# A change to a kernel

A Trainium2 kernel in raw Bass. Each change is traced through the code before it is run; then its result is given, and at the end why.

## The inputs

From the reference program:

~~~python
D_MODEL = 1024
BATCH = 1
SEQ = 256
DEPTH = 1
SSM_WIDTH = D_MODEL // 2
SSM_GROUP = 16
SSM_GROUPS = SSM_WIDTH // SSM_GROUP
SSM_STATE = 64
DT_MIN = 1e-3
DT_MAX = 1e-1
ATTN_HEADS = 8
HEAD_DIM = 64
ATTN_WIDTH = ATTN_HEADS * HEAD_DIM
MOBA_BLOCK = 256
MOBA_TOPK = 3
Q_CHUNK = 64
ROPE_THETA = 500000.0
ROT_DIM = HEAD_DIM // 4
IN_WIDTH = SSM_WIDTH + 3 * ATTN_WIDTH + 2 * D_MODEL
N_EXPERTS = 32
TOP_K = 4
D_FF = D_MODEL
SWIGLU_LIMIT = 7.0
SWIGLU_ALPHA = 1.702
EXPERT_ROWS = 256
RMS_EPS = 1e-5
kernel_name = 'hybrid_s5_moba_moe_block'
_drawn_inputs = setup_inputs
def setup_inputs(seed: int = 0) -> dict:
    key = jax.random.key(seed)
    ks = jax.random.split(key, 32)
    f32 = jnp.float32
    L, D, G, P, C = DEPTH, D_MODEL, SSM_GROUPS, SSM_STATE, SSM_GROUP
    def nrm(k, shape, scale):
        return jax.random.normal(k, shape, f32) * scale
    u01 = jax.random.uniform(ks[8], (L, G), f32)
    return {
        'x': nrm(ks[0], (BATCH, SEQ, D), 1.0),
        'c': nrm(ks[1], (BATCH, D), 1.0),
        'w_ada': nrm(ks[2], (L, D, 6 * D), D ** -0.5),
        'b_ada': nrm(ks[3], (L, 6 * D), 0.01),
        'g_mix': 1.0 + nrm(ks[4], (L, D), 0.01),
        'w_in': nrm(ks[5], (L, D, IN_WIDTH), D ** -0.5),
        'ssm_a_re': -0.5 + nrm(ks[6], (L, G, P), 0.01),
        'ssm_a_im': math.pi * jnp.arange(P, dtype=f32) + nrm(ks[7], (L, G, P), 0.01),
        'ssm_log_dt': math.log(DT_MIN) + u01 * (math.log(DT_MAX) - math.log(DT_MIN)),
        'ssm_b_re': nrm(ks[9], (L, G, P, C), (2 * C) ** -0.5),
        'ssm_b_im': nrm(ks[10], (L, G, P, C), (2 * C) ** -0.5),
        'ssm_c_re': nrm(ks[11], (L, G, C, P), (2 * P) ** -0.5),
        'ssm_c_im': nrm(ks[12], (L, G, C, P), (2 * P) ** -0.5),
        'ssm_d': nrm(ks[13], (L, SSM_WIDTH), 1.0),
        'w_glu': nrm(ks[14], (L, SSM_WIDTH, 2 * D), SSM_WIDTH ** -0.5),
        'w_attn_o': nrm(ks[15], (L, ATTN_WIDTH, D), ATTN_WIDTH ** -0.5),
        'w_out': nrm(ks[16], (L, D, D), D ** -0.5),
        'g_ffn': 1.0 + nrm(ks[17], (L, D), 0.01),
        'w_router': nrm(ks[18], (L, D, N_EXPERTS), D ** -0.5),
        'b_router': nrm(ks[19], (L, N_EXPERTS), 0.01),
        'w_gu': nrm(ks[20], (L, N_EXPERTS, D, 2 * D_FF), D ** -0.5),
        'b_gu': nrm(ks[21], (L, N_EXPERTS, 2 * D_FF), 0.01),
        'w_down': nrm(ks[22], (L, N_EXPERTS, D_FF, D), D_FF ** -0.5),
        'b_down': nrm(ks[23], (L, N_EXPERTS, D), 0.01),
        'g_final': 1.0 + nrm(ks[24], (D,), 0.01),
    }
def setup_inputs(seed=0):
    import zlib
    import numpy as np
    out = dict(_drawn_inputs(seed))
    spreads = {}
    factors = {'g_mix': 6.193,
     'ssm_a_re': 64.0,
     'ssm_log_dt': 20.947,
     'ssm_b_re': 22.472,
     'ssm_b_im': 32.195,
     'ssm_c_re': 25.152,
     'ssm_c_im': 22.018,
     'b_gu': 40.565,
     'b_down': 56.534,
     'g_final': 33.396,
     'ssm_a_im': 5.989,
     'g_ffn': 6.719,
     'b_router': 6.316}
    for name, (base, spread) in spreads.items():
        noise = np.random.default_rng([zlib.crc32(name.encode()), seed]).standard_normal(out[name].shape)
        drawn = base * np.exp(spread * noise) if base else spread * noise
        out[name] = jnp.asarray(drawn.astype(out[name].dtype))
    for name, factor in factors.items():
        out[name] = (out[name] * factor).astype(out[name].dtype)
    return out
~~~

## The kernel

This version passes the check below. Parts that the changes do not touch are left out, as marked.

~~~python
from contextlib import ExitStack
import numpy as np
import concourse.bass as bass
from concourse import mybir
F32 = mybir.dt.float32
I32 = mybir.dt.int32
ALU = mybir.AluOpType
ACT = mybir.ActivationFunctionType
AX = mybir.AxisListType
P = 128
D = 1024
T = 256
TT = T // P
KD = D // P
W = D // 2
# ... lines 16 to 20 left out
CAP = 64
# ... lines 22 to 37 left out
R_C, R_GMIX, R_D, R_ADA, R_WIDE, R_GFFN, R_ALL = 0, 8, 16, 20, 36, 68, 76
RUN = 4
H_COLS, H_SSM, H_ALL = P, P + R_ALL, 2 * P
# ... lines 41 to 60 left out
def head_layout(c, g_mix, ssm_d, b_ada, g_ffn, a_re, a_im, log_dt):
# ... lines 62 to 64 left out
    for at, v in ((R_C, c[0]), (R_GMIX, g_mix[0]), (R_D, ssm_d[0]), (R_ADA, b_ada[0, 0:2 * D])):
        cols[:, at:at + v.shape[0] // P] = v.reshape(-1, P).T
    wide = np.concatenate([b_ada[0, 2 * D:6 * D], g_ffn[0]]).reshape(-1, P, RUN)
# ... lines 68 to 71 left out
def first_layout(w_ada):
    w = w_ada[0, :, 0:2 * D].reshape(KD // 2, 2, P, 2, 2, RUN, P)
# ... lines 74 to 83 left out
def build(nc, x, w_ada, w_in, w_glu, w_attn_o, w_out, w_router, b_router, w_gu, b_gu, w_down, b_down, g_final,
# ... lines 85 to 91 left out
    x_tok = sb("x_tok", [P, TT, D])
    xn_tok = sb("xn_tok", [P, TT, D])
    hT = sb("hT", [P, KD, T])
    cst = sb("cst", [P, C_BIAS + D])
# ... lines 96 to 103 left out
    ident, cols = head[:, 0:P], head[:, H_COLS:H_COLS + R_ALL]
# ... lines 105 to 122 left out
    gaT = xn_tok[:, :, :].rearrange("p i d -> p (i d)").rearrange("p (m t) -> p m t", m=KD)
# ... lines 124 to 126 left out
    gate_mix, gate_ffn = gates[:, 0:D], gates[:, D:D + D // 2]
    tmp = sb("tmp", [P, 2, 512])
# ... lines 129 to 147 left out
    def down_pair(ap, g):
        return ap.rearrange("p (n q) -> p q n", q=4)[:, 2 * g:2 * g + 2, :]
    def rows_of(ap):
        return ap.rearrange("p (q n) -> p q n", q=2)
    def odd_last(ap):
        return ap.rearrange("p (m b) -> p b m", b=RUN)
    def halves(ap):
        return ap.rearrange("p (b m) -> p b m", b=RUN)
    def stored(k):
        return slice(P * (2 * (k % RUN) + k // RUN), P * (2 * (k % RUN) + k // RUN) + P)
    def b_sum(r):
        return tmp[:, r, 0:T].rearrange("p (s c) -> p s c", s=ST)
    b_in = kT.rearrange("p m t -> p (m t)")[:, 0:512].rearrange("p (r s c) -> p r s c", r=2, s=ST)
    work = gbT.rearrange("p m t -> p (m t)")[:, 0:10 * ST].rearrange("p (j s) -> p j s", s=ST)
    sprm = sb("sprm", [P, 5, ST])
    def state(j):
        return sprm[:, j, :] if j < 5 else work[:, j - 5, :]
    blk = z.rearrange("p b r n -> p (b r n)")
    Bblk = blk[:, 0:1024].rearrange("p (r s q c) -> p r s q c", r=2, s=ST, q=2)
    wide = 2048
    phases_at, mixer_at = (zone[:, 4 * wide * j:4 * wide * j + 4 * wide] for j in range(2))
    merged_at = phases_at[:, 2 * wide:3 * wide]
    xpart = zone[:, 16384:19456].bitcast(BF16).rearrange("p (c i d) -> p c i d", c=3, i=TT)
    hg = gates[:, 1536:2048].rearrange("p (f s) -> p f s", f=KD)
# ... lines 172 to 178 stand in the diff
    pick = ptmp[:, 0:TT * CAP // 2].bitcast(BF16).rearrange("p (i s) -> p i s", i=TT)
    hotb = ptmp[:, CAP:2 * CAP]
# ... lines 181 to 187 stand in the diff
    wr = probs[:, 0:256].rearrange("p (k e) -> p k e", k=KD)
    rt = probs[:, 256:640].rearrange("p (j i e) -> p j i e", j=6, i=TT)
    lg = probs[:, 640:704].rearrange("p (i e) -> p i e", i=TT)
    brt = probs[:, 704:736]
    shift_row = lg[0:1, 0, :]
    top = probs[:, 736:752].rearrange("p (i n) -> p i n", i=TT)
    rs = probs[:, 752:760].rearrange("p (i n) -> p i n", i=TT)
    chunk = probs[:, 760:768]
    hot = sb("hot", [P, 3, 48])
    posI = sb("posI", [P, TT, COLS])
    slotI = sb("slotI", [P, COLS])
    itab = sb("itab", [1, 48], I32)
# ... lines 200 to 205 stand in the diff
    w_used = sem("w_used")
    last_gu_in, last_dn_in, early_dn_in = sem("last_gu_in"), sem("last_dn_in"), sem("early_dn_in")
    last_scaled, last_out = sem("last_scaled"), sem("last_out")
    shift_set = sem("shift_set")
    names = """x_in const_in head_in late_in gfin_in out_stored ones_set cond_set sprm_sb Bblk_set
        BT_up BT_sb c_set phases modrow_sb modT_up mod1_sb sq1 xn1 xT_up
        hD_sb hA_sb proj_sb bu_up scanned xs_set xs_read rotated turned_up turned_sb sc_up negmax expd probs
        probsT_up probsT_sb o_up o_sb mod2_sb row_up row_sb y_skip gelu sig_ga sig_gb sigb_set ya_set
        yb_used merged out_up x1 sq2 xn2 x2T_up h2_sb logit_up top_set ex_set sel_set pos_up pos_sb pos_half rT_up
        rT_sb extra_set cum_up hot_set item_up item_sb hotb_set pick_set hg_up hg_sb gated sig_set
        act_set y_sb pw_up pw_sb pwT_set actT_up actT_sb comb_up comb_add sq3 fin_out
        curve_set angle_set pick_half hg_half up_c gate_s xh_set xr_set xm_set rstd_set
        x_split scale1_set turn turned row_max sqsum2 lnD lnA lnP
        cond_half ada_used Bsum_set mask_set phase_hi scale2_set hgl_up hgl_sb sums_set""".split()
    S = {n: sem(n) for n in names}
    def linker(eng, s):
        count = [0]
        def link(ins):
            count[0] += 1
            ins.then_inc(s, 1)
            eng.wait_ge(s, count[0])
        return link
    def square(eng, link, n, own):
        a, b = ecos[:, own, n // 2:n // 2 + 1], esin[:, own, n // 2:n // 2 + 1]
# ... lines 230 to 263 left out
    PRE = len(order)
    use_order = several("first", 0, 1, 2, 3) + several("in", 0) + several("first", 4, 5, 6, 7) + several("in", 2, 1, *range(3, 16))
    use_order += several("ao", 0, 1) + several("glu", 0, 1, 2, 3) + several("out", 0, 1, 2, 3)
    done = {o: n + 1 for n, o in enumerate(use_order)}
    USED = len(use_order)
    def source(kind, n):
        if kind == "first":
            return first_in[n].rearrange("p (k n) -> p k n", k=2)
        if kind == "ada":
            return ada[:, n % KD:n % KD + 1, 2 * D * (1 + n // KD):2 * D * (2 + n // KD)]
        if kind == "in":
            return win[:, 4 * (n % 2):4 * (n % 2) + 4, W * (n // 2):W * (n // 2) + W]
        if kind == "ao":
            return wao[:, :, W * n:W * n + W]
        if kind == "glu":
            j = (0, 2, 1, 3)[n]
            return glu[:, :, W * j:W * j + W]
        return wo[:, 2 * n:2 * n + 2, :]
    PROJ_BANK = (0, 2, 0, 2, 0, 0, 0, 4)
    TURN_BANK = (2, 0)
    MOD_BANK = {1: 6, 2: 2}
    LAST_BANK = (6, 0)
    GU_PIECES, DN_PIECES = 4, 2
    PASS = GU_PIECES + DN_PIECES
# ... lines 288 to 294 stand in the diff
        return ring[:, at_slot(n), :]
    def four(n):
        return ring[:, n:n + 4, :].rearrange("p s n -> p (s n)")
    gu_slots = [mixer_at, four(0), phases_at, four(8)]
    dn_slots = [four(4)[:, 2 * SLOT * j:2 * SLOT * j + 2 * SLOT] for j in range(2)]
    def gu_slot(par, j):
        return gu_slots[2 * par + j // 2].rearrange("p (k n) -> p k n", k=RUN)[:, 2 * (j % 2):2 * (j % 2) + 2, :]
    def dn_slot(j):
        return dn_slots[j].rearrange("p (k n) -> p k n", k=4)
    def slot(n, k):
        return held(n).rearrange("p (k n) -> p k n", k=k)
    with nc.Block() as block:
        @block.sync
        def _(sp):
            sp.dma_start(head[:, :], head_in[:, :]).then_inc(S["head_in"], 16)
            sp.dma_start(x_tok[:, :, :], x[0].rearrange("(i p) d -> p i d", p=P)).then_inc(S["x_in"], 16)
            def wait_free(n):
                if n >= SLOTS:
                    kind, number = order[n - SLOTS]
                    if kind == "ada":
                        sp.wait_ge(S["ada_used"], number + 1)
                    else:
                        sp.wait_ge(w_used, done[kind, number])
            def load_piece(n):
# ... lines 319 to 321 left out
                sp.dma_start(slot(n, src.shape[1]), src).then_inc(arrived[n % SLOTS], 16)
            def gu_rows(e):
                return w_gu[0, bass.ds(e, 1)].rearrange("e (a p b) n -> p (e a) b n", p=P, b=RUN)
            def dn_rows(e):
                return w_down[0, bass.ds(e, 1)].rearrange("e (h p q) n -> p (e h) q n", h=2, p=P)
            def load_gu(e, par, a):
                sp.dma_start(gu_slots[2 * par + a].rearrange("p (k n) -> p k n", k=RUN), gu_rows(e)[:, a]).then_inc(gu_in[GU_PIECES * par + 2 * a], 16)
            def fine_gu(e, par, j):
                b = 2 * (j % 2)
                sp.dma_start(gu_slot(par, j), gu_rows(e)[:, j // 2, b:b + 2]).then_inc(gu_in[GU_PIECES * par + j], 16)
            def load_dn(e, j):
                sp.dma_start(dn_slot(j), dn_rows(e)[:, j]).then_inc(dn_in[j], 16)
            def gu_row(e, par, j, b, s):
                k = 2 * (j % 2) + b
                sp.dma_start(gu_slot(par, j)[:, b:b + 1, :], gu_rows(e)[:, j // 2, k:k + 1]).then_inc(s, 16)
            def dn_two(e, j, b, s):
                sp.dma_start(dn_slot(j)[:, 2 * b:2 * b + 2, :], dn_rows(e)[:, j, 2 * b:2 * b + 2]).then_inc(s, 16)
            def half_gu(e, j, b):
                gu_row(e, e, j, b, gu_in[GU_PIECES * e + j])
            def half_dn(j, b):
                dn_two(0, j, b, dn_in[j])
            for n in range(place["in", 3] + 1):
                load_piece(n)
            sp.dma_start(cst[:, 0:C_ALL], const[:, :]).then_inc(S["const_in"], 16)
            sp.dma_start(b_in.rearrange("p r s c -> p (r s c)"), b_laid[:, :]).then_inc(S["const_in"], 16)
            sp.dma_start(CT.rearrange("p r m n -> p (r m n)"), c_laid[:, :]).then_inc(S["const_in"], 16)
            for n in range(place["in", 3] + 1, place["glu", 0]):
                load_piece(n)
            sp.wait_ge(S["sc_up"], HEADS // 2)
            half_gu(0, 0, 0)
            for n in range(place["glu", 0], place["ada", 8]):
                load_piece(n)
            sp.wait_ge(S["xs_read"], KW)
            half_gu(0, 1, 0), half_gu(0, 1, 1)
            for n in range(place["ada", 8], place["out", 0]):
                load_piece(n)
            sp.wait_ge(w_used, done["ao", 1])
            half_gu(0, 0, 1)
            for n in range(place["out", 0], PRE):
                load_piece(n)
            for j in range(4):
                wait_free(PRE + j)
                half_gu(0, 2 + j // 2, j % 2)
            for j in range(4):
                wait_free(PRE + 4 + j)
                half_dn(j // 2, j % 2)
            sp.wait_ge(S["merged"], 2)
            half_gu(1, 0, 0), half_gu(1, 0, 1), half_gu(1, 1, 1)
            for j in range(4):
                wait_free(PRE + 8 + j)
                half_gu(1, 2 + j // 2, j % 2)
# ... lines 373 to 380 stand in the diff
                    load_gu(e, par, a)
            def next_dn(i, e, part=range(DN_PIECES)):
                for j in part:
                    sp.wait_ge(w_used, i * PASS + (USED - PASS + GU_PIECES + j + 1))
                    load_dn(e, j)
            def next_fine_gu(e, par, part=range(GU_PIECES)):
                for j in part:
                    sp.wait_ge(w_used, e * PASS + (USED - 2 * PASS + j + 1))
# ... lines 389 to 401 stand in the diff
                next_dn(2 * q, 2 * q)
            with sp.Fori(AHEAD, HALF_AHEAD) as q:
                next_gu(2 * q, 2 * q, 0, (0,))
                next_dn(2 * q - 1, 2 * q - 1)
                next_gu(2 * q, 2 * q, 0, (1,))
                next_gu(2 * q + 1, 2 * q + 1, 1, (0,))
                next_dn(2 * q, 2 * q)
                next_gu(2 * q + 1, 2 * q + 1, 1, (1,))
            with sp.Fori(HALF_AHEAD, COARSE // 2) as q:
                next_dn(2 * q - 1, 2 * q - 1)
                next_gu(2 * q, 2 * q, 0)
                next_dn(2 * q, 2 * q)
                next_gu(2 * q + 1, 2 * q + 1, 1)
            next_dn(COARSE - 1, COARSE - 1)
            next_gu(COARSE, COARSE, 0)
            next_dn(COARSE, COARSE)
            for e in range(COARSE + 1, EXPERTS - 1):
                next_fine_gu(e, e % 2)
                next_dn(e, e)
            z = EXPERTS - 1
            next_fine_gu(z, 1, (0, 1, 2))
            sp.wait_ge(w_used, z * PASS + (USED - 2 * PASS + GU_PIECES))
            gu_row(z, 1, 3, 0, gu_in[GU_PIECES + 3]), gu_row(z, 1, 3, 1, last_gu_in)
            next_dn(z, z, (0,))
            sp.wait_ge(w_used, z * PASS + (USED - PASS + GU_PIECES + DN_PIECES))
            dn_two(z, 1, 0, dn_in[1]), dn_two(z, 1, 1, last_dn_in)
            sp.wait_ge(S["item_sb"], 5)
            count = sp.value_load(icnt[0:1, 0:1], min_val=EXPERTS, max_val=ITEMS)
            with sp.If(count > EXPERTS):
                with sp.Fori(EXPERTS // 2, (ITEMS + 1) // 2) as q:
                    for par in range(2):
                        with sp.If(2 * q + par < count):
                            e = sp.value_load(itab[0:1, bass.ds(2 * q + par, 1)], min_val=0, max_val=EXPERTS - 1)
                            next_gu(2 * q + par, e, par)
                            next_dn(2 * q + par, e)
            for i, h in ((0, 0), (0, 1), (1, 0)):
                own = slice(W * h, W * h + W)
                sp.wait_ge(S["fin_out"], 2 * i + h + 1)
                sp.dma_start(out[0, P * i:P * i + P, own], x_tok[:, i, own]).then_inc(S["out_stored"], 16)
            sp.wait_ge(S["out_stored"], 32 * TT)
        @block.tensor
        def _(pe):
# ... lines 444 to 448 left out
            def warm(n):
                for _ in range(n):
                    mm(ps[:, 7, 0:P], ident, ident, start=True, stop=True, skip_group_check=True)
# ... lines 452 to 454 left out
            def first_products(a):
# ... lines 456 to 462 left out
                last.then_inc(w_used, 1)
            def first_columns(half):
                pe.wait_ge(S["modrow_sb"], half + 1)
                for cb in range(2):
                    last = nc.tensor.transpose(ps[:, 5 + half, P * cb:P * cb + P], first_row[half][:, P * cb:P * cb + P], ident)
                last.then_inc(S["modT_up"], 1)
            def x_columns(ks):
                for k in ks:
                    for i in range(TT):
                        last = nc.tensor.transpose(xT_bank(k)[:, P * i:P * i + P], xn_tok[:, i, P * k:P * k + P], ident)
# ... lines 473 to 484 left out
            def proj(g, h, part=(0, 1, 2, 3), ms=(0, 1, 2, 3)):
# ... lines 486 to 513 left out
                if part[-1] == 3 and ms[-1] == 3:
                    last.then_inc(w_used, 1)
# ... lines 516 to 541 left out
            def b_columns():
                pe.wait_ge(S["mod1_sb"], 2)
                for r in range(2):
                    pe.wait_ge(S["Bblk_set"], 2 * r + 2)
                    for m in range(KW):
                        last = nc.tensor.transpose(ps[:, 6 + r, P * m:P * m + P],
                                                   Bblk[:, r, 4 * m:4 * m + 4].rearrange("p s q c -> p (s q c)"), ident)
                last.then_inc(S["BT_up"], 1)
            def turned_columns(n):
                pe.wait_ge(S["proj_sb"], 2 + n)
                pe.wait_ge(S["rotated"], n + 1)
                for m in range(KW):
                    for i in range(TT):
                        c0 = (m % 2) * T + P * i
                        last = nc.tensor.transpose(ps[:, TURN_BANK[n] + m // 2, c0:c0 + P], (q_tok, k_tok)[n][:, i, P * m:P * m + P], ident)
# ... lines 557 to 574 left out
            def probs_columns(p):
                pe.wait_ge(S["probs"], 4 * p + 4)
                for h in range(2):
                    for j in range(3):
                        last = nc.tensor.transpose(ps[:, HEAD_BANK[h], P * j:P * j + P], prob[:, h, P * j:P * j + P], ident)
# ... lines 580 to 631 left out
            def modulation_columns(n):
                pe.wait_ge(S["modrow_sb"], 2 + n)
                for cb in range(4):
                    last = nc.tensor.transpose(ps[:, MOD_BANK[n], P * cb:P * cb + P], modrow.rearrange("p (n b) -> p b n", b=RUN)[:, cb, :], ident)
                last.then_inc(S["modT_up"], 1)
            def gate_row(n):
                pe.wait_ge(S["mod2_sb"], n + 1)
                for k in range(KD):
                    t = (GT1, GT2)[n] + k
                    rows, bank = (slice(0, P), 6 + k // 4) if n == 0 else (slice(CAP * (k // 4), CAP * (k // 4) + CAP), 7)
                    own = ps[rows, bank, :].rearrange("p (n b) -> p b n", b=RUN)[:, k % RUN]
                    last = mm(own, mod[:, t:t + 1].to_broadcast([P, rows.stop - rows.start]), ident, start=True, stop=True, skip_group_check=True)
                last.then_inc(S["row_up"], 1)
            for n in range(2):
# ... lines 646 to 655 left out
                last.then_inc(w_used, 1)
# ... lines 657 to 659 left out
            for n, b in enumerate((4, 6, 0, 2)):
# ... lines 661 to 673 left out
                last.then_inc(w_used, 1)
# ... lines 675 to 677 left out
            def fill(n):
                mm(ps[:, 7, 0:n], ident, cst[:, 0:n], start=True, stop=True, skip_group_check=True)
# ... lines 680 to 685 left out
            def router_columns(i, ks):
                for k in ks:
                    last = nc.tensor.transpose(x2T_bank(i, k), wide_order(x_tok[:, i, :])[:, k // RUN, k % RUN, :], ident)
                last.then_inc(S["x2T_up"], 1)
            def router(i, ks):
# ... lines 691 to 695 left out
                if ks[-1] == KD - 1:
                    last.then_inc(S["logit_up"], 1)
            def router_shift():
# ... lines 699 to 702 left out
                last.then_inc(S["logit_up"], 1)
            def router_shift_rows():
                pe.wait_ge(shift_set, 1)
                mm(ps[:, 3, 2 * EXPERTS:3 * EXPERTS], ones[0:1, :], shift_row, start=True, stop=True,
                   skip_group_check=True).then_inc(S["logit_up"], 1)
# ... lines 708 to 732 left out
            for h in range(2):
                for n in range(4):
# ... lines 735 to 755 left out
                    if h == 1:
                        last.then_inc(w_used, 1)
# ... lines 758 to 781 left out
            for f in range(KD):
                last = mm(ps[:, 2 + f // 4, CAP * (f % 4):CAP * (f % 4) + CAP], xn_tok[:, 1, stored(f)], pick32,
# ... lines 784 to 799 left out
            def further_items():
                own = slice(3 * EXPERTS, P)
                pe.wait_ge(S["pos_sb"], 2)
                for j, src in enumerate((rt[:, 1], rt[:, 2])):
                    for i in range(TT):
                        last = mm(ps[own, 3, T * j + P * i:T * j + P * i + P], src[:, i, :], ident, start=True, stop=True,
# ... lines 806 to 816 left out
                for i in range(TT):
                    for a in (0, CAP):
                        t = P * i + a
                        mm(ps[a:a + CAP, 4, 16 * i:16 * i + OVER], rowT[:, 0, t:t + CAP], hot[own, 0, EXPERTS:ITEMS], start=True, stop=False,
                           skip_group_check=True)
                        mm(ps[a:a + CAP, 4, 16 * i:16 * i + OVER], ones[own, 0:CAP], hot[own, 1, EXPERTS:ITEMS], start=False, stop=True,
                           skip_group_check=True)
                mm(ps[:, 4, 2 * CAP:2 * CAP + OVER], ones[own, :], hot[own, 1, EXPERTS:ITEMS], start=True, stop=True, skip_group_check=True)
                mm(ps[0:1, 6, 8:8 + ITEMS], cst[:, C_E:C_E + 1], hot[:, 0, 0:ITEMS], start=True, stop=True,
                   skip_group_check=True).then_inc(S["item_up"], 1)
            def positions(i, first):
                if first:
                    pe.wait_ge(S["rT_sb"], 1)
                else:
                    pe.wait_ge(S["pw_sb"], i)
                for h in range(2):
                    last = mm(ps[CAP * h:CAP * h + CAP, 5, :], hotb[3 * EXPERTS:P, :], brow[3 * EXPERTS:P, 0:2 * T],
                              start=True, stop=True, skip_group_check=True)
                last.then_inc(S["pw_up"], 1)
            def combine(i, t):
                if t == 0:
                    pe.wait_ge(S["y_sb"], i)
                    pe.wait_ge(S["pwT_set"], i)
                for h in range(2):
# ... lines 841 to 849 stand in the diff
                if first:
                    pe.wait_ge(S["hgl_sb"], 1)
                else:
                    pe.wait_ge(S["hotb_set"], i + 1)
                    gate_up_biases()
                    pe.wait_ge(S["hg_sb"], i + 1)
                for j in range(GU_PIECES):
                    if first and j == 1:
                        expert_counts()
                    if first and j == 2:
                        pe.wait_ge(S["hg_sb"], 1)
                    if first and j == 3:
                        further_items()
                    pe.wait_ge(gu_in[GU_PIECES * par + j], odd if j % 2 else turn * 16 + 16)
                    w = gu_slot(par, j)
                    for kk in range(2):
                        if last_expert and j == GU_PIECES - 1 and kk == 1:
                            pe.wait_ge(last_gu_in, 16)
                        for b in range(2):
                            for h in range(2):
                                last = mm(ps[CAP * h:CAP * h + CAP, b, :], hg[:, 2 * j + kk, :],
                                          w[:, kk, D * b + 512 * h:D * b + 512 * h + 512],
                                          start=False, stop=(j == GU_PIECES - 1 and kk == 1), skip_group_check=True)
                    last.then_inc(w_used, 1)
                    if j == 1 and not first:
                        combine(i, 0)
# ... lines 876 to 882 stand in the diff
                        pe.wait_ge(S["x_split"], TT)
                    gather()
                if first:
                    pe.wait_ge(S["rT_sb"], 1)
                else:
                    pe.wait_ge(S["y_sb"], i)
                own = slice(2 * EXPERTS, 3 * EXPERTS)
                for h in range(2):
                    last = mm(ps[CAP * h:CAP * h + CAP, 3, :], hotb[own, :], brow[own, 512 * h:512 * h + 512],
                              start=True, stop=False, skip_group_check=True)
                if first:
                    last.then_inc(S["comb_up"], 2 * TT)
                positions(i, first)
# ... lines 896 to 913 stand in the diff
                            last = mm(ps[CAP * h:CAP * h + CAP, 3, :], actT[:, q, j, :], row[:, 512 * h:512 * h + 512],
                                      start=False, stop=(j == DN_PIECES - 1 and q == 3), skip_group_check=True)
                    last.then_inc(w_used, 1)
            item(0, 0, 1, first=True, odd=32)
            gate_row(1)
# ... lines 919 to 926 stand in the diff
            count = pe.value_load(icnt[0:1, 0:1], min_val=EXPERTS, max_val=ITEMS)
            for e in range(COARSE + 1, EXPERTS):
                item(e, e % 2, (e + 1) // 2 + 1 - e % 2, last_expert=(e == EXPERTS - 1), odd=FINE_GU + 16 * ((e - COARSE + 1) // 2))
            with pe.If(count > EXPERTS):
                pe.wait_ge(S["pick_set"], EXPERTS + 1)
                gather()
                with pe.Fori(EXPERTS // 2, (ITEMS + 1) // 2) as q:
                    for par in range(2):
                        with pe.If(2 * q + par < count):
                            item(2 * q + par, par, q + 1)
                pe.wait_ge(S["hg_sb"], count + 1)
                spread_final()
            pe.wait_ge(S["y_sb"], count)
            pe.wait_ge(S["pwT_set"], count)
            pe.wait_ge(S["comb_add"], count * 4)
            for t in range(TT):
                for h in range(2):
                    half = slice(CAP * h, CAP * h + CAP)
                    mm(ps[:, LAST_BANK[t] + h, :], pickwT[half, P * t:P * t + P], ysb[half, :], start=True, stop=True).then_inc(S["comb_up"], 1)
        @block.scalar
        def _(act):
            link = linker(act, S["lnA"])
            act.wait_ge(S["lnD"], 1)
            link(nc.scalar.activation(stat[:, 1, :], stat[:, 3, :], ACT.Exp))
# ... lines 951 to 962 left out
            nc.scalar.activation(stat[:, 1, :], stat[:, 0, :], ACT.Sqrt, bias=stat[:, 3, 0:1], scale=1.0 / D).then_inc(S["sq1"], 1)
            def first_row_copy(half):
                act.wait_ge(w_used, done["first", 4 * half + 3])
# ... lines 966 to 977 left out
            def projected(g, dst):
                b = PROJ_BANK[g]
                act.wait_ge(w_used, done["in", 2 * g + 1])
# ... lines 981 to 1026 left out
            for j in range(2):
                act.dma_start(brow[EXPERTS * j:EXPERTS * j + EXPERTS, :], b_gu[0, :, D * j:D * j + D]).then_inc(S["late_in"], 16)
# ... lines 1029 to 1039 left out
            def sigmoid_b(h):
                act.wait_ge(w_used, done["glu", 2 * h + 1])
# ... lines 1042 to 1048 left out
            nc.scalar.copy(gate_mix, ps[:, 6:8, :].rearrange("p b n -> p (b n)")).then_inc(S["row_sb"], 1)
# ... lines 1050 to 1054 left out
            nc.scalar.activation(stat[:, 1, 0:1], stat[:, 0, 0:1], ACT.Sqrt, bias=stat[:, 3, 0:1], scale=1.0 / D).then_inc(S["sq2"], 1)
# ... lines 1056 to 1060 left out
            nc.scalar.copy(xpart[:, 1, 0], xn_tok[:, 0, :]).then_inc(S["xm_set"], 1)
# ... lines 1062 to 1064 left out
            nc.scalar.activation(mx[:, 0, 2:3], mx[:, 0, 0:1], ACT.Identity, bias=stat[:, 3, 0:1], scale=1.0 / D).then_inc(S["sqsum2"], 1)
# ... lines 1066 to 1072 left out
            nc.scalar.activation(stat[:, 1, 1:2], mx[:, 0, 1:2], ACT.Sqrt, bias=mx[:, 0, 2:3], scale=1.0 / D).then_inc(S["sq2"], 1)
            act.wait_ge(S["rstd_set"], 2)
            nc.scalar.activation(halves(xn_tok[:, 1, :]), odd_last(x_tok[:, 1, :]), ACT.Copy, scale=stat[:, 2, 1:2]).then_inc(S["sq2"], 1)
            act.wait_ge(S["sq2"], 3)
            nc.scalar.copy(xpart[:, 0, 1], xn_tok[:, 1, :]).then_inc(S["xh_set"], 1)
# ... lines 1078 to 1081 left out
            nc.scalar.copy(xpart[:, 1, 1], xn_tok[:, 1, :]).then_inc(S["xm_set"], 1)
# ... lines 1083 to 1087 left out
            def item(i, first=False):
                for g in range(2):
                    pair = slice(2 * P * g, 2 * P * g + 2 * P)
                    act.wait_ge(S["gated"], i * 2 + (g + 1))
                    nc.scalar.activation(sig[:, pair], gate[:, pair], ACT.Sigmoid, scale=ALPHA).then_inc(S["sig_set"], 1)
                for j in range(2):
                    act.wait_ge(S["actT_up"], i * 2 + (j + 1))
                    nc.scalar.copy(actT[:, 2 * j:2 * j + 2].rearrange("p j h s -> p (j h s)"),
                                   ps[:, j, 0:T]).then_inc(S["actT_sb"], 1)
                act.wait_ge(S["pw_up"], i + 1)
                if first:
                    act.wait_ge(S["x_split"], TT)
                else:
                    act.wait_ge(S["pwT_set"], i)
                nc.scalar.copy(poswt, ps[:, 5, :]).then_inc(S["pw_sb"], 1)
            item(0, first=True)
            act.wait_ge(S["row_up"], 4)
            nc.scalar.copy(gate_ffn, ps[:, 7, :]).then_inc(S["row_sb"], 1)
            with act.Fori(1, EXPERTS) as i:
                item(i)
            act.wait_ge(S["item_sb"], 5)
            count = act.value_load(icnt[0:1, 0:1], min_val=EXPERTS, max_val=ITEMS)
            with act.If(count > EXPERTS):
                with act.Fori(EXPERTS, ITEMS) as i:
                    with act.If(i < count):
                        item(i)
            nc.scalar.activation(stat[:, 1, :], stat[:, 3, :], ACT.Sqrt).then_inc(S["sq3"], 1)
            act.wait_ge(S["sq3"], 1)
            for i in range(TT):
                act.wait_ge(S["comb_add"], count * 4 + (2 * i + 2))
                nc.scalar.activation(late[:, D * i:D * i + D], x_tok[:, i, :], ACT.Square, accum_out=mx[:, i, 0:1]).then_inc(S["sqsum2"], 1)
                act.wait_ge(S["sqsum2"], 4 + i + 1)
                nc.scalar.activation(stat[:, 1, i:i + 1], mx[:, i, 0:1], ACT.Sqrt, bias=stat[:, 3, 0:1], scale=1.0 / D).then_inc(S["sq3"], 1)
            act.wait_ge(last_scaled, 2)
            nc.scalar.activation(x_tok[:, 1, W:D], ysb, ACT.Copy, scale=stat[:, 2, 1:2]).then_inc(last_out, 1)
            act.wait_ge(last_out, 1)
            act.dma_start(out[0, P:T, W:D], x_tok[:, 1, W:D]).then_inc(S["out_stored"], 16)
        @block.gpsimd
        def _(pool):
# ... lines 1127 to 1140 left out
            pool.wait_ge(w_used, done["first", 7])
            nc.gpsimd.tensor_copy(identb, ident).then_inc(S["mask_set"], 1)
# ... lines 1143 to 1160 left out
        def _(dve):
# ... lines 1162 to 1200 left out
            def normalized():
                dve.wait_ge(S["sq1"], 1)
                link(V.reciprocal(stat[:, 2, :], stat[:, 1, :]))
                for i in range(TT):
                    V.tensor_scalar(xn_tok[:, i, :], x_tok[:, i, :], stat[:, 2, i:i + 1], None, ALU.mult).then_inc(S["xn1"], 1)
# ... lines 1206 to 1230 left out
            def level(n):
                square(V, link, n, LOW)
                double(V, link, n, LOW, (tmp[:, 0], tmp[:, 1]) if n < T // 2 else (ptmp, probs))
# ... lines 1234 to 1239 left out
            double(V, link, 8, LOW, (tmp[:, 0], tmp[:, 1]))
# ... lines 1241 to 1245 left out
            double(V, link, T // 4, LOW, (tmp[:, 0], tmp[:, 1]))
# ... lines 1247 to 1249 left out
            t0, t1 = (tmp[:, j, T:2 * T].rearrange("p (s c) -> p s c", s=ST) for j in range(2))
# ... lines 1251 to 1255 left out
            def rotary(n):
                heads = (q_tok, k_tok)[n].rearrange("p i (h d) -> p i h d", d=HD)[:, :, :, 0:2 * HALF]
                t = tmp[:, 0, 0:TT * HEADS * 2 * HALF].rearrange("p (i h e) -> p i h e", i=TT, h=HEADS)
# ... lines 1259 to 1273 left out
            def recurrence(j):
# ... lines 1275 to 1277 left out
                t0, t1 = (tmp[:, r, :].rearrange("p (s t) -> p s t", s=2) for r in range(2))
# ... lines 1279 to 1322 left out
            def ada_part(a):
# ... lines 1324 to 1328 left out
                elif a == KD:
                    dve.wait_ge(w_used, done["in", 15])
# ... lines 1331 to 1347 left out
            def attended(h):
                dve.wait_ge(S["sig_gb"], 1)
                dve.wait_ge(w_used, done["ao", h])
# ... lines 1351 to 1377 left out
            dve.wait_ge(S["logit_up"], 1)
# ... lines 1379 to 1384 left out
            def add_rows_of(i, n, width, banks):
                part = slice(n, n + width)
                scr = xn_tok[:, i, part]
                link(V.tensor_tensor(scr, banks, gate_mix[:, part], ALU.mult))
# ... lines 1389 to 1394 left out
            def chosen(i):
                dve.wait_ge(S["logit_up"], i + 3)
# ... lines 1397 to 1418 left out
            add_rows_of(0, 0, D, ps[:, 4:6, :].rearrange("p b n -> p (b n)"))
            dve.wait_ge(S["logit_up"], 2)
# ... lines 1421 to 1429 left out
            V.scalar_tensor_tensor(halves(xn_tok[:, 0, :]), odd_last(x_tok[:, 0, :]), stat[:, 2, 0:1], halves(xpart[:, 0, 0]),
# ... lines 1431 to 1434 left out
            V.tensor_tensor(xpart[:, 2, 0], xn_tok[:, 0, :], xpart[:, 1, 0], ALU.subtract).then_inc(S["x_split"], 1)
            dve.wait_ge(w_used, USED)
# ... lines 1437 to 1460 left out
            V.tensor_tensor(xn_tok[:, 1, :], xn_tok[:, 1, :], xpart[:, 0, 1], ALU.subtract).then_inc(S["xr_set"], 1)
# ... lines 1462 to 1475 left out
            V.tensor_tensor(xpart[:, 2, 1], xn_tok[:, 1, :], xpart[:, 1, 1], ALU.subtract).then_inc(S["x_split"], 1)
# ... lines 1477 to 1501 left out
                                       ALU.is_equal, ALU.mult).then_inc(S["pwT_set"], 1)
            def scaled_rows(i):
                dve.wait_ge(w_used, i * PASS + USED)
                V.tensor_tensor(ysb, ps[:, 3, :], gate_ffn, ALU.mult).then_inc(S["y_sb"], 1)
            def add_rows(i, t, bank=6):
                for h in range(2):
                    dve.wait_ge(S["comb_up"], i * 4 + (2 * t + h + 1))
                    V.tensor_tensor(x_tok[:, t, 512 * h:512 * h + 512], x_tok[:, t, 512 * h:512 * h + 512], ps[:, bank + h, :],
                                    ALU.add).then_inc(S["comb_add"], 1)
            def item(i, first=False, last_expert=False):
                dve.wait_ge(S["hg_up"], i + 1)
                choose(i + 1)
                if not first:
                    weights_of(i - 1, i)
                    scaled_rows(i)
                    dve.wait_ge(S["comb_add"], i * 4)
                    add_rows(i, 0)
                dve.wait_ge(w_used, i * PASS + (USED + GU_PIECES))
                pair = [slice(2 * P * g, 2 * P * g + 2 * P) for g in range(2)]
                for g in range(2):
                    V.tensor_scalar(rows_of(gate[:, pair[g]]), down_pair(ps[:, 0, :], g), LIMIT, None, ALU.min).then_inc(S["gated"], 1)
                for g in range(2):
                    V.tensor_scalar(rows_of(up[:, pair[g]]), down_pair(ps[:, 1, :], g), LIMIT, -LIMIT, ALU.min, ALU.max).then_inc(S["up_c"], 1)
                    dve.wait_ge(S["sig_set"], i * 2 + (g + 1))
# ... lines 1526 to 1532 stand in the diff
                    add_rows(i, 1)
                if not last_expert:
                    modulated(i + 2)
                dve.wait_ge(S["actT_up"], i * 2 + 2)
                expert_of(i + 1)
            item(0, first=True)
            dve.wait_ge(S["item_up"], 1)
            V.tensor_copy(posI[:, :, EXPERTS:ITEMS], ps[:, 4, 0:TT * 16].rearrange("p (i n) -> p i n", i=TT)[:, :, 0:OVER]).then_inc(S["item_sb"], 1)
            V.tensor_copy(slotI[:, 0:EXPERTS], cst[:, C_SL:C_SL + 1].to_broadcast([P, EXPERTS])).then_inc(S["item_sb"], 1)
            V.tensor_scalar(slotI[:, EXPERTS:ITEMS], ps[:, 4, 2 * CAP:2 * CAP + OVER], -1.0, cst[:, C_SL:C_SL + 1], ALU.mult, ALU.add).then_inc(S["item_sb"], 1)
            V.tensor_copy(itab[:, 0:ITEMS], ps[0:1, 6, 8:8 + ITEMS]).then_inc(S["item_sb"], 1)
            V.tensor_scalar(icnt[:, 0:1], ps[0:1, 6, 2:3], float(EXPERTS), None, ALU.add).then_inc(S["item_sb"], 1)
            dve.wait_ge(S["item_sb"], 5)
            dve.wait_ge(S["row_sb"], 2)
            with dve.Fori(1, EXPERTS - 1) as i:
                item(i)
            item(EXPERTS - 1, last_expert=True)
            count = dve.value_load(icnt[0:1, 0:1], min_val=EXPERTS, max_val=ITEMS)
            with dve.If(count > EXPERTS):
                modulated(EXPERTS + 1)
                with dve.Fori(EXPERTS, ITEMS) as i:
                    with dve.If(i < count):
                        item(i)
            weights_of(count - 1, count)
# ... lines 1557 to 1560 left out
            V.tensor_tensor(ysb, x_tok[:, 1, W:D], gfin[1], ALU.mult).then_inc(last_scaled, 1)
# ... lines 1562 to 1572 left out
def kernel(**inputs):
# ... lines 1574 to 1583 left out
    out = nc.dram_tensor("out_0", (1, T, D), F32, kind="ExternalOutput").ap()
# ... lines 1585 to 1587 left out
~~~

## The check

Each version is built for the chip and then run in the instruction-level simulator with its race detector on. The run must end, and the outputs must be finite and agree with the reference within bounds. A version can fail by a data race, a semaphore race, a deadlock, NaN or inf, wrong values, a read of memory that it has not written, or a refusal by the build. The simulator fills memory that was never written with NaN and refuses most reads of bytes that still belong to an earlier tile.

## Change 1, to the kernel above

~~~diff
--- before.py
+++ after.py
@@ -172,7 +172,7 @@
     modrow = gates[:, 1536:2048]
     ada_sum = {1: merged_at, 2: hT.rearrange("p k t -> p (k t)")}
     late = hT.rearrange("p k t -> p (k t)")
-    gate, up, sig, act_ = (late[:, 512 * j:512 * j + 512] for j in range(4))
+    gate, up = (late[:, 512 * j:512 * j + 512] for j in range(2))
     squares = tmp.rearrange("p r n -> p (r n)")
     actT = tmp[:, 0, :].rearrange("p (j h s) -> p j h s", j=4, h=2)
     ysb = tmp[:, 1, :]
@@ -181,7 +181,7 @@
     pick32 = ptmp[:, 2 * CAP:3 * CAP]
     wr2 = ptmp[:, 256:512].rearrange("p (k e) -> p k e", k=KD)
     gfin_row = [a[32 * h:32 * h + 1, :] for h in range(2) for a in (xn_tok[:, 1, 3 * T:4 * T], condb[:, :, :].rearrange("p k n -> p (k n)"))]
-    early_rows = [gate_mix, xn_tok[:, 0, :]]
+    early_rows = [gate_mix, xn_tok[:, 0, :], late[:, D:2 * D]]
     poswt, pickwT = xn_tok[:, 1, 0:2 * T], xn_tok[:, 1, 2 * T:3 * T]
     brow = cst[:, C_BIAS:C_BIAS + D]
     rowT = brow[3 * EXPERTS:P, 0:2 * T].rearrange("p (j t) -> p j t", j=2)
@@ -200,6 +200,7 @@
     icnt = sb("icnt", [1, 2], I32)
     ps = ctx.enter_context(nc.psum_tensor("ps", [P, 8, 512], F32))
     gfin = [ps[:, b, :] for b in (2, 4)]
+    sig = ps[:, 4, :]
     arrived = [sem(f"arrived{s}") for s in range(SLOTS)]
     gu_in = [sem(f"gu_in{s}") for s in range(2 * 4)]
     dn_in = [sem(f"dn_in{s}") for s in range(2)]
@@ -288,7 +289,7 @@
     FINE, AHEAD, HALF_AHEAD, COARSE = 5, 6, 10, 28
     FINE_GU = 16 * 4
     WARM = (12, 5, 5, 2)
-    EARLY = 4
+    EARLY = 6
     def at_slot(n):
         return (n - PRE) % SLOTS
     def held(n):
@@ -373,8 +374,10 @@
             half_gu(1, 1, 0)
             sp.wait_ge(S["x1"], 3)
             sp.wait_ge(S["x_split"], 1)
-            for b in range(2):
-                sp.dma_start(early_rows[b], dn_rows(EARLY)[:, 1, 2 + b]).then_inc(early_dn_in, 16)
+            for b in range(3):
+                if b == 2:
+                    sp.wait_ge(S["logit_up"], 4)
+                sp.dma_start(early_rows[b], dn_rows(EARLY)[:, 1, 1 + b]).then_inc(early_dn_in, 16)
             def next_gu(i, e, par, part=(0, 1)):
                 for a in part:
                     sp.wait_ge(w_used, i * PASS + (USED - 2 * PASS + 2 * a + 2))
@@ -389,13 +392,14 @@
                     fine_gu(e, par, j)
             for e in range(1, FINE):
                 next_fine_gu(e + 1, (e + 1) % 2)
-                if e == EARLY:
-                    next_dn(e, e, (0,))
-                    sp.wait_ge(w_used, e * PASS + (USED - PASS + GU_PIECES + DN_PIECES))
-                    dn_two(e, 1, 0, dn_in[1])
-                else:
-                    next_dn(e, e)
-            with sp.Fori(FINE // 2 + 1, AHEAD) as q:
+                next_dn(e, e)
+            next_gu(EARLY, EARLY, 0)
+            next_dn(FINE, FINE)
+            next_gu(EARLY + 1, EARLY + 1, 1)
+            next_dn(EARLY, EARLY, (0,))
+            sp.wait_ge(w_used, EARLY * PASS + (USED - PASS + GU_PIECES + DN_PIECES))
+            sp.dma_start(dn_slot(1)[:, 0:1, :], dn_rows(EARLY)[:, 1, 0:1]).then_inc(dn_in[1], 16)
+            with sp.Fori(EARLY // 2 + 1, AHEAD) as q:
                 next_gu(2 * q, 2 * q, 0)
                 next_dn(2 * q - 1, 2 * q - 1)
                 next_gu(2 * q + 1, 2 * q + 1, 1)
@@ -841,9 +845,9 @@
                     pe.wait_ge(S["comb_add"], i * 4 + max(2 * t + h - 1, 0))
                     half = slice(CAP * h, CAP * h + CAP)
                     mm(ps[:, 6 + h, :], pickwT[half, P * t:P * t + P], ysb[half, :], start=True, stop=True).then_inc(S["comb_up"], 1)
-            def spread_final():
+            def spread_final(rows=range(4)):
                 pe.wait_ge(S["gfin_in"], 64)
-                for r in range(4):
+                for r in rows:
                     own = slice(32 * (r // 2), 32 * (r // 2) + 1)
                     mm(gfin[r // 2][:, T * (r % 2):T * (r % 2) + T], ones[own, :], gfin_row[r], start=True, stop=True, skip_group_check=True)
             def item(i, par, turn, first=False, last_expert=False, odd=FINE_GU, early=False):
@@ -876,7 +880,7 @@
                 if not first:
                     combine(i, 1)
                 if last_expert:
-                    spread_final()
+                    spread_final((0, 1))
                 else:
                     pe.wait_ge(S["pick_set"], i + 2)
                     if first:
@@ -896,18 +900,20 @@
                 for j in range(4):
                     if j % 2 == 0:
                         pe.wait_ge(S["act_set"], i * 2 + (j // 2 + 1))
-                    last = nc.tensor.transpose(ps[:, j // 2, P * (j % 2):P * (j % 2) + P], act_[:, P * j:P * j + P], ident)
+                    last = nc.tensor.transpose(ps[:, j // 2, P * (j % 2):P * (j % 2) + P], up[:, P * j:P * j + P], ident)
                     if j % 2 == 1:
                         last.then_inc(S["actT_up"], 1)
+                if last_expert:
+                    spread_final((2, 3))
                 for j in range(DN_PIECES):
                     pe.wait_ge(dn_in[j], i * 16 + 32)
                     w = dn_slot(j)
                     for q in range(4):
                         if last_expert and j == DN_PIECES - 1 and q == 2:
                             pe.wait_ge(last_dn_in, 16)
-                        if early and j == DN_PIECES - 1 and q == 2:
-                            pe.wait_ge(early_dn_in, 32)
-                        row = early_rows[q - 2] if early and j == DN_PIECES - 1 and q >= 2 else w[:, q]
+                        if early and j == DN_PIECES - 1 and q == 1:
+                            pe.wait_ge(early_dn_in, 48)
+                        row = early_rows[q - 1] if early and j == DN_PIECES - 1 and q >= 1 else w[:, q]
                         if j == 0 and q % 2 == 0:
                             pe.wait_ge(S["actT_sb"], i * 2 + (q // 2 + 1))
                         for h in range(2):
@@ -919,8 +925,10 @@
             item_table()
             for q in range(FINE // 2):
                 item(2 * q + 1, 1, q + 1, odd=q * 16 + 32)
-                item(2 * q + 2, 0, q + 2, odd=q * 16 + 48, early=(2 * q + 2 == EARLY))
-            with pe.Fori(FINE // 2, COARSE // 2) as q:
+                item(2 * q + 2, 0, q + 2, odd=q * 16 + 48)
+            item(FINE, 1, EARLY // 2)
+            item(EARLY, 0, EARLY // 2 + 1, early=True)
+            with pe.Fori(EARLY // 2, COARSE // 2) as q:
                 item(2 * q + 1, 1, q + 1)
                 item(2 * q + 2, 0, q + 2)
             pe.wait_ge(S["item_sb"], 5)
@@ -1526,7 +1534,7 @@
                     V.tensor_tensor(gate[:, pair[g]], gate[:, pair[g]], sig[:, pair[g]], ALU.mult).then_inc(S["gate_s"], 1)
                     dve.wait_ge(S["gate_s"], i * 2 + (g + 1))
                     dve.wait_ge(S["up_c"], i * 2 + (g + 1))
-                    V.scalar_tensor_tensor(act_[:, pair[g]], up[:, pair[g]], 1.0, gate[:, pair[g]], ALU.add, ALU.mult).then_inc(S["act_set"], 1)
+                    V.scalar_tensor_tensor(up[:, pair[g]], up[:, pair[g]], 1.0, gate[:, pair[g]], ALU.add, ALU.mult).then_inc(S["act_set"], 1)
                 if first:
                     dve.engine_nop().then_inc(S["comb_add"], 2 * TT)
                 else:
~~~

### Trace

1. The hunks.
- `late` views: `gate, up` keep `late[:, 0:1024]`. `sig` and `act_` leave `late[:, 1024:2048]`.
- `early_rows` gains `late[:, D:2*D]`.
- `sig = ps[:, 4, :]`, all of PSUM bank 4.
- `EARLY` goes from 4 to 6.
- sync: three early row DMAs, the third behind `logit_up` 4, 48 on `early_dn_in`.
- sync: the expert loads around items 5, 6 and 7 are unrolled, and `dn_in[1]` for item 6 covers one row.
- `spread_final(rows)` is split: rows 0, 1 (bank 2) at the old place, rows 2, 3 (bank 4) after the transposes.
- The transposes read `up`. The early wait becomes 48 at `q == 1`.
- Tensor item loop: items 5 and 6 are unrolled, and the Fori starts at 3.
- Vector: the activation result is written over `up`.

2. Is every expert still loaded once, in order? Sync loop e = 1..4: `next_fine_gu` loads 2, 3, 4, 5 and `next_dn` loads 1, 2, 3, 4. Then come gu 6, dn 5, gu 7 and dn 6 (piece 0, then one row of piece 1). Fori(4, 6) gives q = 4: gu 8, dn 7, gu 9, dn 8, and q = 5: gu 10, dn 9, gu 11, dn 10. `HALF_AHEAD` onward is unchanged. Nothing is missing or doubled.

3. Do the `gu_in` thresholds hold?
- Parity 0, even pieces: item 0 gives 32, item 2 makes 48, item 4 makes 64, item 6 makes 80. `item(EARLY, 0, 4)` waits 4*16+16 = 80.
- Parity 1: item 1 gives 32, item 3 48, item 5 64. `item(FINE, 1, 3)` waits 64.
- Odd pieces stop at 64 in both parities until the fine loads after `COARSE`, and `FINE_GU` is 64.
- Item 7 in the Fori has turn 4 and waits 80 on even pieces, which matches.
These counts close.

4. Do `dn_in` and the reuse wait hold for item 6? `dn_in[1]` is 32 after item 0 and gains 16 for each of items 1 to 6, so 128. The consumer waits 6*16+32 = 128. The reuse wait is 36+USED-6+6 = USED+36, the end of item 5's six pieces, so slot 1 is free. Rows: b = 0, 1, 2 load `dn_rows(EARLY)[:, 1, 1]`, `[.., 2]`, `[.., 3]`, and `early_rows[q - 1]` for q = 1, 2, 3 picks the same three. The wait of 48 is the full count of three DMAs on that semaphore, so sharing it is safe.

5. Is `late[:, D:2*D]` free when the third early DMA lands? `late` aliases `hT`, which is also `ada_sum[2]`. The DMA is behind `x1` 3, `x_split` 1 and `logit_up` 4. `router`, `router_shift` and `router_shift_rows` increment `logit_up`, and `chosen(1)` waits for 4. The reads of `hT` in the router stand in left-out lines (691 to 695), so this rests on 4 being the last router count. Nothing printed contradicts that. Item code now writes only `late[:, 0:1024]`. The final Square writes `late[:, D:2*D]` for i = 1 after `comb_add` of all items, long after item 6. No fault is shown.

6. Is the in-place `up` safe? The instruction reads and writes the same elements at the same index. Transposes wait for `act_set` i*2+1 and i*2+2. The next write of `up`, in item i+1, is behind `dve.wait_ge(w_used, i * PASS + (USED + GU_PIECES))` for that item, and the tensor queue reaches those increments after item i's transposes and the down matmuls that need `actT_sb`. This closes.

7. Is bank 4 free of the tensor engine while `sig` lives there? In item 0 the tensor engine's transposes wait for `act_set` 2, after both reads of `sig`. The overflow matmuls into `ps[a:a+CAP, 4, ...]` come in `item_table()`, after item 0. Their vector reads end before `dve.wait_ge(S["item_sb"], 5)`, and item 1's `gated` increments follow that, so ScalarE's item 1 write is ordered behind them. In the last expert, rows 2 and 3 now follow the transposes, again after `act_set`. For further items, ScalarE needs `gated`, which needs the `w_used` of those items, after the first `spread_final`. The second spread follows all items. The banks used by `gather()` are left out.

8. Is the new operand legal? `sig` is fp32, ScalarE may write PSUM with a 4-byte dtype, and the vector multiply has one PSUM input (`sig`) and one SBUF input (`gate`). This is legal.

9. Do ScalarE and VectorE meet in bank 4? ScalarE, for g = 0 and 1:
`act.wait_ge(S["gated"], i * 2 + (g + 1))`
`activation(sig[:, pair], gate[:, pair], ACT.Sigmoid, ...)`.
VectorE first issues both `gated` instructions, then for g = 0 the `up` clamp, `dve.wait_ge(S["sig_set"], i * 2 + (g + 1))`, and the multiply that reads `sig[:, pair[0]]`. With i = 0:
- both `gated` counts come before VectorE's wait for `sig_set` 1;
- ScalarE's first Sigmoid writes bank 4 columns 0 to 255 and sets `sig_set` to 1;
- ScalarE's second Sigmoid writes bank 4 columns 256 to 511 and needs only `gated` 2, already given;
- VectorE's first multiply reads bank 4 columns 0 to 255 and needs only `sig_set` 1.
Nothing orders the second Sigmoid against the first multiply. The bytes are disjoint, but bank and all four quadrants are the same. The PSUM page of the Trainium skill says two engines on one bank and quadrant at once raise `PSUM_COLLISION`, disjoint columns included, and that guarding must be by bank. While `sig` was in SBUF this overlap was harmless.

10. Can the two meet in time, or only on paper? In warm items, the second Sigmoid may finish during the `up` clamp. Each vector step on 256 PSUM elements is near 390 ns and each Sigmoid near 360 ns, so the margin is small. In item 0 the last printed ScalarE work before the items uses Sqrt and copies, so a table load may delay the first Sigmoid. VectorE then sits in the `sig_set` 1 wait, and its multiply starts just as the second Sigmoid runs. Either way no semaphore separates them, and the same pattern repeats in every item.

11. Does the printed item code otherwise keep banks apart? Transposes go to bank 0 and then bank 1, each copied by ScalarE after its own `actT_up`. `combine` alternates banks 6 and 7 behind `comb_add`. The half-by-half handshake on `sig` is the one place that splits a single bank between engines.

12. Load counts, early rows, the in-place `up` and `spread_final` all close as far as printed. The finding is step 9: ScalarE writing the second half of bank 4 with no order against VectorE reading the first half. It would be met first in item 0. The forecast is a data race of the PSUM bank kind. The doubt is whether the detector judges by bank or only by bytes.

Verdict before the run: it fails with a data race (chance of passing: 27 in 100).

### Result

The version failed with a data race.

~~~text
PsumBankConflict: PSUM bank conflict (core 0): DVE READ(ps) and the earlier Activation WRITE(ps) both use PSUM bank 4, partitions 0-31, and nothing orders them: the earlier instruction is Activation instruction #107 and engine DVE is only synchronized with Activation instructions through #106.
Prior Instruction I-3814 : ACT Activation wait:S[gated]>=2 out=[dt.float32@ps_set+2304:[[4096, 128], [1, 256]]] in=[dt.float32@hT_set+256:[[2048, 128], [1, 256]], 0, 1.702, 0] func=ActivationFunctionType.Sigmoid  update:S[sig_set]++1
Current Instruction I-4896 : DVE TensorTensor wait:S[sig_set]>=1 out=[dt.float32@hT_set:[[2048, 128], [1, 256]]] in=[dt.float32@hT_set:[[2048, 128], [1, 256]], dt.float32@ps_set+2048:[[4096, 128], [1, 256]]] op=AluOpType.mult  update:S[gate_s]++1
~~~

## Trying a fix

Step 9 found this. I-3814 is the second Sigmoid, Activation #107, behind `gated` 2; I-4896 is item 0's first multiply, whose `sig_set` wait of 1 reaches only #106. Both Sigmoids must precede either bank 4 read, so both multiplies must wait for count `i * 2 + 2`.

~~~diff
--- before.py
+++ after.py
@@ -1531,5 +1531,5 @@
                 for g in range(2):
                     V.tensor_scalar(rows_of(up[:, pair[g]]), down_pair(ps[:, 1, :], g), LIMIT, -LIMIT, ALU.min, ALU.max).then_inc(S["up_c"], 1)
-                    dve.wait_ge(S["sig_set"], i * 2 + (g + 1))
+                    dve.wait_ge(S["sig_set"], i * 2 + 2)
                     V.tensor_tensor(gate[:, pair[g]], gate[:, pair[g]], sig[:, pair[g]], ALU.mult).then_inc(S["gate_s"], 1)
                     dve.wait_ge(S["gate_s"], i * 2 + (g + 1))
~~~

Both bank 4 writes now end before the first read. No deadlock arises: both `gated` increments precede the wait, and the second Sigmoid needs nothing later from VectorE. Item i+1's Sigmoid needs a `gated` issued after VectorE waited on both `gate_s` counts of item i, so it stays ordered. The remaining risk is a hidden second fault in left-out uses of bank 4 or `hT`, or in the unrolled loads; their printed counts close. Chance of passing: 85 in 100.

The patched version passed the check.

The run confirms that the raised wait removes the conflict in the simulator; the patched version was not run on a chip. It cures the fault and keeps `sig` in bank 4 with the rest of the change. It gives up the overlap of the second Sigmoid with the first multiply. Only the wait for `g = 0` changes: at `g = 1`, `i * 2 + (g + 1)` was already `i * 2 + 2`. One wait before that loop's first multiply would also do. The try's "must" is stricter than the rule: a wait on `gate_s` for `i * 2 + 1` before the second Sigmoid would also order it against the first multiply.

## Why change 1 failed

The deciding rule, in the message and on the Trainium skill's PSUM page, is that two engines' accesses are kept apart by bank and quadrant, not by address. Before the change `sig` was a slice of `late` in SBUF, where the same handshake sufficed.

A chip can be harmed. The page says that colliding readers mostly get wrong data, while a write that collided only with a read landed intact. Whether the two overlap in time on a chip is not run.

The trace in hindsight. The forecast was right. Step 9 decided it. The `gu_in` 80 and 64, the `dn_in` 128 and USED+36 recount correctly.

Step 10's "each Sigmoid near 360 ns" is unsupported: it fits the errata table's PSUM-to-SBUF row, (172 + 256)/1.2, but this Sigmoid reads SBUF and writes PSUM. The ScalarE page's measured form with immediate scale and bias gives 186 + 0.833 × 256, about 399 ns. The verdict does not rest on it.

The message settles step 12's doubt: the detector judges by bank. Step 5 rested on left-out router lines. Step 7 rested on left-out `gather()` lines and on the overflow matmuls being in `item_table()`. The patched version keeps the loads, the early rows, the in-place `up`, `sig` in bank 4 and the split `spread_final`, so those closures stand in the simulator.

To carry over. When a buffer filled and drained half by half between ScalarE and VectorE moves from SBUF to PSUM, check whether both halves share a bank and a quadrant. A semaphore per half does not order the writer of the second half against the reader of the first, and where the halves share a bank and a quadrant that order is needed, in either direction.
